# A change to a kernel

A Trainium2 kernel in raw Bass. Each change is traced through the code before it is run; then its result is given, and at the end why.

## The inputs

From the reference program:

~~~python
D_MODEL = 1024
BATCH = 1
SEQ = 1024
DEPTH = 1
DEC_BATCH = 1
DEC_SEQ = 64
PAST_LEN = 512
CHUNK = 64
Q_BLOCK = 128
H_FOX = 8
HD_FOX = 64
D_FOX = H_FOX * HD_FOX
D_CONV = 512
CONV_WIDTH = 31
CONV_STATE = CONV_WIDTH - 1
H_MEM = 4
HD_MEM = 128
D_MEM = H_MEM * HD_MEM
N_MEM = 256
N_BRANCH = 3
PEER_HEADS = 8
PEER_NKEYS = 128
PEER_N = PEER_NKEYS * PEER_NKEYS
PEER_DK = 256
PEER_TOPK = 16
PEER_TOK_BLOCK = 128
EPS = 1e-6
OFF_Q = 0
OFF_K = OFF_Q + D_FOX
OFF_V = OFF_K + D_FOX
OFF_F = OFF_V + D_FOX
OFF_GLU = OFF_F + H_FOX
OFF_MQ = OFF_GLU + 2 * D_CONV
OFF_G = OFF_MQ + D_MEM
IN_COLS = OFF_G + N_BRANCH * D_MODEL
kernel_name = 'fox_conformer_memory_peer_stream_step'
_drawn_inputs = setup_inputs
def setup_inputs(seed: int = 0) -> dict:
    key = jax.random.key(seed)
    ks = iter(jax.random.split(key, 40))
    def nrm(shape, scale):
        return jax.random.normal(next(ks), shape, jnp.float32) * scale
    def gain(shape):
        return 1.0 + nrm(shape, 0.05)
    L = DEPTH
    return {
        'x_prompt': nrm((BATCH, SEQ, D_MODEL), 1.0),
        'x_sample': nrm((DEC_BATCH, DEC_SEQ, D_MODEL), 1.0),
        'mem_prompt': nrm((BATCH, N_MEM, D_MODEL), 1.0),
        'cache_fox_k': nrm((L, DEC_BATCH, PAST_LEN, H_FOX, HD_FOX), 1.0),
        'cache_fox_v': nrm((L, DEC_BATCH, PAST_LEN, H_FOX, HD_FOX), 1.0),
        'cache_fox_logf': jax.nn.log_sigmoid(2.5 + nrm((L, DEC_BATCH, PAST_LEN, H_FOX), 0.5)),
        'cache_conv': nrm((L, DEC_BATCH, CONV_STATE, D_CONV), 0.5),
        'cache_mem_k': nrm((L, DEC_BATCH, N_MEM, H_MEM, HD_MEM), 1.0),
        'cache_mem_v': nrm((L, DEC_BATCH, N_MEM, H_MEM, HD_MEM), 1.0),
        'norm1_w': gain((L, D_MODEL)),
        'w_in': nrm((L, D_MODEL, IN_COLS), D_MODEL ** -0.5),
        'b_forget': 2.5 + nrm((L, H_FOX), 0.5),
        'fox_q_norm': gain((L, HD_FOX)),
        'fox_k_norm': gain((L, HD_FOX)),
        'w_fox_o': nrm((L, D_FOX, D_MODEL), D_FOX ** -0.5),
        'w_dw': nrm((L, CONV_WIDTH, D_CONV), CONV_WIDTH ** -0.5),
        'b_dw': nrm((L, D_CONV), 0.02),
        'conv_ln_w': gain((L, D_CONV)),
        'conv_ln_b': nrm((L, D_CONV), 0.02),
        'w_conv_o': nrm((L, D_CONV, D_MODEL), D_CONV ** -0.5),
        'mem_norm_w': gain((L, D_MODEL)),
        'w_mem_kv': nrm((L, D_MODEL, 2 * D_MEM), D_MODEL ** -0.5),
        'mem_q_norm': gain((L, HD_MEM)),
        'mem_k_norm': gain((L, HD_MEM)),
        'w_mem_o': nrm((L, D_MEM, D_MODEL), D_MEM ** -0.5),
        'w_out': nrm((L, D_MODEL, D_MODEL), D_MODEL ** -0.5),
        'norm2_w': gain((L, D_MODEL)),
        'peer_w_q': nrm((L, D_MODEL, PEER_HEADS * PEER_DK), D_MODEL ** -0.5),
        'peer_keys1': nrm((L, PEER_HEADS, PEER_NKEYS, PEER_DK // 2), (PEER_DK // 2) ** -0.5),
        'peer_keys2': nrm((L, PEER_HEADS, PEER_NKEYS, PEER_DK // 2), (PEER_DK // 2) ** -0.5),
        'peer_u': nrm((L, PEER_N, D_MODEL), D_MODEL ** -0.5),
        'peer_v': nrm((L, PEER_N, D_MODEL), 0.3),
    }
def setup_inputs(seed=0):
    import zlib
    import numpy as np
    out = dict(_drawn_inputs(seed))
    spreads = {}
    factors = {'cache_fox_logf': 21.532,
     'fox_q_norm': 4.113,
     'b_dw': 2.803,
     'conv_ln_b': 4.258,
     'mem_q_norm': 7.335}
    for name, (base, spread) in spreads.items():
        noise = np.random.default_rng([zlib.crc32(name.encode()), seed]).standard_normal(out[name].shape)
        drawn = base * np.exp(spread * noise) if base else spread * noise
        out[name] = __import__('jax').numpy.asarray(drawn.astype(out[name].dtype))
    for name, factor in factors.items():
        out[name] = (out[name] * factor).astype(out[name].dtype)
    return out
~~~

## The kernel

This version passes the check below. Parts that the changes do not touch are left out, as marked.

~~~python
from contextlib import ExitStack
import concourse.bass as bass
from concourse import mybir
F32 = mybir.dt.float32
F32R = mybir.dt.float32r
U32 = mybir.dt.uint32
ALU = mybir.AluOpType
ACT = mybir.ActivationFunctionType
AX = mybir.AxisListType.X
P = 128
D = 1024
KC = D // P
SEQ = 1024
NT = SEQ // P
SAM = 64
SAMPLE = NT
# ... lines 17 to 25 left out
NH, NK, TOPK = 8, 128, 16
# ... lines 27 to 93 left out
    def __init__(self, chunk, at, j=0):
        self.chunk, self.at, self.j = chunk, at, j
# ... lines 96 to 102 left out
        elif name in ("ga", "gb"):
# ... lines 104 to 110 left out
        before = groups[:i]
# ... lines 112 to 116 left out
def front(nc, io, scr, c, head_qT, head_kT):
# ... lines 118 to 124 left out
    with Phase(nc, "front") as p:
        xh, xl = (p.sb(f"x_T_{n}", [P, KC, SEQ + SAM], F32R) for n in ("upper", "lower"))
        wh, wl = ([p.sb(f"w_{n}{b}", [P, KC, BANK], F32R) for b in range(2)] for n in ("upper", "lower"))
        p.side = "right"
        raw = p.sb("w_raw", [P, KC, BANK])
        p.side = None
        fw, fh, fl = p.sb("f_w", [P, KC, HF]), p.sb("f_upper", [P, KC, HF], F32R), p.sb("f_lower", [P, KC, HF], F32R)
        y = p.sb("x_and_conv_y", [P, 2, CONV_OUT])
        x = [y[:, b, 0:D] for b in range(2)]
        with nc.sbuf_tensor("front_mem_T_upper", [P, KC, NMEM], F32R) as mh, nc.sbuf_tensor("front_mem_T_lower", [P, KC, NMEM], F32R) as ml:
# ... lines 135 to 165 left out
        s_raw, s_wh, s_wl = p.sems("w_in_sbuf", KC), p.sem("w_upper"), p.sem("w_lower")
# ... lines 167 to 199 left out
        with nc.Block() as block:
            @block.sync
            def _(sp):
# ... lines 203 to 205 left out
                def load_w(ci):
                    name = IN_CHUNKS[ci]
                    if ci:
                        sp.wait_ge(s_wl, S0 + KC * ci)
                    src = (io["w_mem_kv"][0, :, (name == "mv") * BANK:((name == "mv") + 1) * BANK] if name in ("mk", "mv")
                           else io["w_in"][0, :, column[name]:column[name] + BANK])
                    for k in range(KC):
# ... lines 213 to 232 left out
                def store(g):
                    if g.kind in ("copy", "gate"):
# ... lines 235 to 238 left out
                        elif g.chunk == "v":
                            dst = v_s if g.at == SAMPLE else v_p[g.at]
# ... lines 241 to 244 left out
                    elif g.chunk in ("k", "mk"):
                        sp.wait_ge(s_norm, S0 + g.norm + 1)
                        dst = mem_k[g.at] if g.chunk == "mk" else k_s if g.at == SAMPLE else k_p[g.at]
# ... lines 248 to 256 left out
                def store_norm_turned(g):
# ... lines 258 to 264 left out
                    else:
                        at = SEQ + PAST if g.at == SAMPLE else t0
# ... lines 267 to 284 left out
                def load_first():
# ... lines 286 to 289 left out
                    sp.wait_ge(s_wl, S0 + KC * len(IN_CHUNKS))
# ... lines 291 to 334 left out
            def _(pool):
# ... lines 336 to 342 left out
                for ci in range(len(IN_CHUNKS)):
# ... lines 344 to 346 left out
                    for k in range(KC):
                        pool.wait_ge(s_raw[k], S0 + 16 * (ci + 1))
                        pool.tensor_copy(wh[b][:, k, :], raw[:, k, :]).then_inc(s_wh, 1)
                        pool.wait_ge(s_wh, S0 + KC * ci + k + 1)
# ... lines 351 to 357 left out
            def _(pe):
# ... lines 359 to 361 left out
                def turn_x(xi):
# ... lines 363 to 366 left out
                    for k in range(KC):
# ... lines 368 to 379 left out
                def group(g):
# ... lines 381 to 387 left out
                    for k in range(KC):
                        if g.i == first[g.chunk] and g.kind != "f":
                            pe.wait_ge(s_wl, S0 + KC * ci + k + 1)
                        for m, (xpart, part) in enumerate((("upper", "upper"), ("upper", "lower"), ("lower", "upper"))):
                            xs = xh if xpart == "upper" else xl
                            if g.kind in ("ga", "gb", "f"):
# ... lines 394 to 397 left out
                                ins = pe.matmul(out, w, xs[:, k, t0:t0 + n], start=(k == 0 and m == 0), stop=(k == KC - 1 and m == 2))
                            else:
                                xi = NT + 1 + g.at if g.chunk in ("mk", "mv") else g.at
                                xs = turned_x(xi, xpart)
                                ins = pe.matmul(pC[0:g.rows, bank, :], xs[:, k, :], (wh if part == "upper" else wl)[b][:, k, :],
                                                start=(k == 0 and m == 0), stop=(k == KC - 1 and m == 2))
# ... lines 404 to 461 left out
            def _(act):
# ... lines 463 to 469 left out
                def upper(xi):
# ... lines 471 to 477 left out
                    for k in range(KC):
# ... lines 479 to 518 left out
                def keep_turned(ti, n):
                    act.wait_ge(s_turn, S0 + ti + 1)
                    if ti >= 2:
                        act.wait_ge(s_tout[ti % 2], S0 + 32 * (ti // 2))
                    act.activation(stage[:, ti % 2, :, 0:n], pT[:, turned_of(ti), :].rearrange("p (h t) -> p h t", t=P)[:, :, 0:n], ACT.Copy)\
                       .then_inc(s_turnk, 1)
# ... lines 525 to 530 left out
                for g in groups:
                    if g.i - TURN_LAG - 1 >= 0 and groups[g.i - TURN_LAG - 1].kind == "norm":
                        o = groups[g.i - TURN_LAG - 1]
                        keep_turned(turn_index[o.i], o.rows)
                    if 0 <= g.i - first["ga"] - 1 < CACHED:
                        keep_turned(MEMS + g.i - first["ga"] - 1, P)
# ... lines 537 to 539 left out
                for g in norm_groups[-TURN_LAG - 1:]:
                    keep_turned(turn_index[g.i], g.rows)
            @block.vector
            def _(dve):
# ... lines 544 to 552 left out
                def lower(xi):
# ... lines 554 to 556 left out
                    for k in range(KC):
# ... lines 558 to 681 left out
class Unit:
    def __init__(self, n):
# ... lines 684 to 689 left out
        sample = self.tile == SAMPLE
# ... lines 691 to 700 left out
        self.first, self.last = self.tile in (0, 4, SAMPLE), self.tile in (3, 7, SAMPLE)
# ... lines 702 to 705 left out
        self.at, self.cols = units[0].q_at, sum(v.rows for v in units)
# ... lines 707 to 711 left out
    step = -FOX_AHEAD
    for u in units:
        step = max(step, u.n - (FOX_AHEAD if u.fox else MEM_AHEAD))
        u.step, u.col_at = step, u.n % COLUMNS
        u.banks = [2 * (u.n % 2), 2 * (u.n % 2) + 1] if u.fox else [u.n % 4]
        u.slot, u.at = (u.n % PROBS, 0) if u.fox else (u.n // 2 % PROBS, u.n % 2 * BANK)
        before = units[:u.n]
# ... lines 719 to 728 left out
def blocks_at(n, spans):
    head, tile = n // (NT + 1), n % (NT + 1)
    now = []
    if 4 <= tile < SAMPLE and head < HF + HM:
        s = spans[3 * head]
        now.append((s, [b for b in range(len(s.blocks)) if b * 4 // len(s.blocks) == tile - 4]))
    for h, place in ((head, tile - SAMPLE), (head - 1, tile + 1)):
# ... lines 736 to 892 left out
                        if u.step + 1 == n:
                            scaled(u)
                    for u in units:
                        if u.step == n:
                            exps(u)
            @block.vector
            def _(dve):
                def maxes(u):
                    k = u.col_at
                    dve.wait_ge(s_scores, S0 + u.n + 1)
                    dve.wait_ge(s_exp, S0 + max(0, u.n - COLUMNS + 1))
                    if u.fox:
                        own = scores_of(u)[:, u.keys - u.rows:u.keys]
                        dve.tensor_tensor(own, own, c.causal[0:u.rows, 0:u.rows], ALU.add).then_inc(s_masked, 1)
                        dve.wait_ge(s_masked, S0 + u.n + 1)
                    dve.tensor_reduce(top[0:u.rows, k:k + 1], scores_of(u), AX, ALU.max, negate=True).then_inc(s_max, 1)
                def row_scale(u):
                    k = u.col_at
                    dve.wait_ge(s_exp, S0 + u.n + 1)
                    o = u.n - COLUMNS
                    if o >= FOX_UNITS:
                        dve.wait_ge(s_mscaled, S0 + o - FOX_UNITS + 1)
                    elif o >= 0:
                        dve.wait_ge(s_scaled, S0 + o + 1)
                    dve.reciprocal(inv[0:u.rows, k:k + 1], total[0:u.rows, k:k + 1]).then_inc(s_inv, 1)
                def out(s):
                    dve.wait_ge(s_sums, S0 + s.n + 1)
                    if s.fox:
                        mine = slice(s.b * DF, (s.b + 1) * DF)
                        dve.tensor_copy(foxT[mine, s.h // 2, s.at:s.at + s.cols], O[mine, s.n % 2, 0:s.cols]).then_inc(s_o, 1)
                    else:
                        dve.tensor_copy(memT[:, s.h, s.at:s.at + s.cols], O[:, s.n % 2, 0:s.cols]).then_inc(s_o, 1)
                for n in range(-FOX_AHEAD, END):
                    if 0 <= n < UNITS:
                        keep(dve, lambda dst, src: dve.tensor_copy(dst, src), units[n], 1)
                    for u in units:
                        if u.step + 1 == n:
                            row_scale(u)
                    for u in units:
                        if u.step == n:
                            maxes(u)
                    for s, some in blocks_at(n, spans):
                        if len(s.blocks) - 1 in some:
                            out(s)
U_RING, V_RING = 8, 8
GROUP = 4
# ... lines 939 to 945 stand in the diff
def tile_of(n):
    return min(n // (NH * TOPK), SAMPLE)
def head_of(n):
    if n < NH * TOPK * NT:
        return n // TOPK, n % TOPK
    n -= NH * TOPK * NT
    return NH * NT + n // (TOPK // 2), n % (TOPK // 2)
def head_end(H):
    return TOPK * (H + 1) if H < NH * NT else NH * TOPK * NT + TOPK // 2 * (H - NH * NT + 1)
def tile_end(t):
    return head_end(NH * (t + 1) - 1)
class Weights:
    def __init__(self, phase, name, source):
        self.source, self.pieces = source, source.shape[0] // P
        self.buf = phase.sb(name, [P, self.pieces, source.shape[1]])
        self.ready = phase.sem(f"{name}_in_sbuf")
    def load(self, sp):
        for k in range(self.pieces):
            sp.dma_start(self.buf[:, k, :], self.source[k * P:(k + 1) * P, :]).then_inc(self.ready, 16)
    def wait(self, eng):
        eng.wait_ge(self.ready, S0 + 16 * self.pieces)
class Late:
    def __init__(self, nc, io, p, first_head):
        self.p = p
        sb = p.sb
        self.h2, self.h2T, self.x2 = sb("h2", [P, D]), sb("h2_T", [P, KC, P]), [sb("x2_0", [P, D])]
        self.keysT = sb("keys_T", [P, 2 * NH, NK])
        self.stats, self.mv, self.std, self.rstd = sb("ln_stats", [P, 6]), sb("ln_mean_var", [P, 2]), sb("ln_std", [P, 1]), sb("ln_scale", [P, 1])
        self.ss, self.root, self.inv = sb("x2_sum", [P, 1]), sb("x2_root", [P, 1]), sb("x2_scale", [P, 1])
        self.idx, self.g = sb("expert_idx", [P, HEADS_AHEAD, TOPK], U32), sb("expert_gate", [P, HEADS_AHEAD, TOPK])
        self.twins = sb("twin_identity", [P, SAM])
        self.twin_idx, self.twin_g = sb("twin_idx", [P, HEADS_AHEAD, TOPK // 2], U32), sb("twin_gate", [P, HEADS_AHEAD, TOPK // 2])
        self.dots, self.gl, self.wt = (sb(n, [P, COLS]) for n in ("dots", "gelu", "weights"))
        self.qs, self.qT = sb("q", [P, 2 * NK]), sb("q_T", [P, 2, P])
        self.top, self.topi, self.topf = sb("side_top", [P, 2, TOPK]), sb("side_idx", [P, 2, TOPK], U32), sb("side_idx_f", [P, 2, TOPK])
        self.hot = sb("one_hot", [P, 2 * TOPK * TOPK])
        self.best, self.pos = sb("best", [P, TOPK]), sb("best_pos", [P, TOPK], U32)
        self.split, self.splitf = sb("pos_split", [P, 2, TOPK], U32), sb("pos_split_f", [P, 2, TOPK])
        self.pick, self.iota = sb("picked", [P, 2 * TOPK]), sb("iota", [P, TOPK])
        self.ebias, self.ex, self.esum, self.einv = sb("exp_bias", [P, 1]), sb("exps", [P, TOPK]), sb("exp_sum", [P, 1]), sb("exp_scale", [P, 1])
        with Lent(nc, None) as lent:
            self.foxT, self.memT = lent.sb("fox_T", [P, DC // P, SEQ + SAM]), lent.sb("mem_T", [P, HM, SEQ + SAM])
            lent.sem = p.sem
            self.w_branch = {n: Weights(lent, f"w_{n}_o", io[f"w_{n}_o"][0]) for n in ("fox", "mem", "conv")}
        self.u = [sb(f"u_rows{k}", [P, D]) for k in range(U_RING)]
        self.v = [sb(f"v_rows{k}", [P, D]) for k in range(V_RING)]
        self.x2.append(sb("x2_1", [P, D]))
        self.mT, self.gain = sb("merged_T", [P, KC, P]), sb("norm2_gain", [P, D])
# ... lines 994 to 998 left out
        half = NH // 2 * 2 * NK
        self.w_out = Weights(p, "w_out", io["w_out"][0])
        self.w_q = [Weights(p, "w_q_low", io["peer_w_q"][0][:, 0:half])]
        with Lent(nc, "right") as lent:
# ... lines 1003 to 1005 left out
            self.mT0, self.gain0 = lent.sb("merged_T_0", [P, KC, P]), lent.sb("norm2_gain_0", [P, D])
        self.w_q.append(Weights(p, "w_q_high", io["peer_w_q"][0][:, half:2 * half]))
def merge_and_experts(nc, io, scr, c, L, p):
# ... lines 1009 to 1012 left out
    cand, crest = hot[:, 0:TOPK * TOPK], hot[:, TOPK * TOPK:]
# ... lines 1014 to 1040 left out
    with nc.Block() as block:
        @block.sync
        def _(sp):
            def load_y(t):
                n, at = TILE_ROWS[t], SEQ + HIST if t == SAMPLE else t * P
                sp.wait_ge(s_yturn, S0 + max(0, t - 1))
                sp.dma_start(y[t % 2][:, :, 0:n], scr["y"].rearrange("j p t -> p j t")[:, :, at:at + n]).then_inc(s_yin[t % 2], 16)
            def load_gates(r):
                t, br = r // 3, r % 3
                if t <= SAMPLE:
# ... lines 1051 to 1053 left out
            def load_x(t):
                halves = [io["x_sample"][0]] * 2 if t == SAMPLE else [x_p[t, 0:SAM, :], x_p[t, SAM:P, :]]
# ... lines 1056 to 1058 left out
            for s, (name, dst) in enumerate((("peer_keys1", h2), ("peer_keys2", x2[0]))):
                sp.dma_start(dst[:].rearrange("p (h d) -> p h d", h=NH), io[name][0].rearrange("h k d -> k h d")).then_inc(s_keys, 16)
            load_gates(0)
            load_gates(1)
            load_y(1)
            L.w_out.load(sp)
            sp.dma_start(L.gain0[:], io["norm2_w"][0].partition_broadcast(P)).then_inc(s_gain, 16)
            L.w_q[0].load(sp)
            sp.wait_ge(s_kturn, S0 + NH)
            load_x(0)
            for t in range(NT + 1):
                n = TILE_ROWS[t]
                for br in range(3):
                    load_gates(3 * t + br + 2)
                if t + 2 <= SAMPLE:
                    load_y(t + 2)
                if t:
                    sp.wait_ge(s_merged, S0 + t + 1)
                    sp.dma_start(scr["m"][t, 0:n, :], m[t % 2][0:n, :]).then_inc(s_mout[t % 2], 16)
                if t == SAMPLE:
                    sp.dma_start(scr["m"][t, n:P, :], m[t % 2][0:n, :]).then_inc(s_mout[t % 2], 16)
            sp.wait_ge(s_mout[0], S0 + 16 * (NT // 2 + 1))
            sp.wait_ge(s_mout[1], S0 + 16 * (NT // 2))
            def load_merged(t):
                sp.wait_ge(s_hturn, S0 + t)
                sp.wait_ge(s_place, S0 + t)
                sp.dma_start(h2[:], scr["m"][t]).then_inc(s_m, 16)
            load_merged(1)
            L.w_q[1].load(sp)
            sp.dma_start(gain[:], io["norm2_w"][0].partition_broadcast(P)).then_inc(s_gain, 16)
            load_x(1)
            for t in range(1, NT):
                load_merged(t + 1)
                sp.wait_ge(s_y, S0 + t)
                sp.dma_start(y_p[t - 1], x2[(t - 1) % 2][:]).then_inc(s_yout, 16)
                sp.wait_ge(s_yout, S0 + 16 * t)
                load_x(t + 1)
            sp.wait_ge(s_y, S0 + NT)
            sp.dma_start(y_p[NT - 1], x2[(NT - 1) % 2][:]).then_inc(s_yout, 16)
            sp.wait_ge(s_y, S0 + NT + 1)
            sp.dma_start(io["y_sample"][0], x2[SAMPLE % 2][0:SAM, :]).then_inc(s_yout, 16)
            sp.wait_ge(s_yout, S0 + 16 * (NT + 1))
        @block.gpsimd
        def _(pool):
            pool.iota(iota[:], pattern=[[1, TOPK]], base=0, channel_multiplier=0,
                      allow_small_or_imprecise_dtypes=True).then_inc(s_iota, 1)
            pool.wait_ge(s_prod, S0 + HALVES)
# ... lines 1106 to 1112 stand in the diff
                        if H >= NH * NT:
                            pool.wait_ge(s_tidx, S0 + 2 * (H - NH * NT + 1))
                        else:
                            pool.wait_ge(s_done, S0 + H + 1)
                    if n >= U_RING:
# ... lines 1118 to 1129 stand in the diff
                if h == 0:
                    pe.wait_ge(s_keys, S0 + 32)
                if h >= 2:
                    pe.wait_ge(s_kkeep, S0 + h - 1)
                for s, src in enumerate((h2, x2[0])):
                    ins = pe.transpose(pH[:, h % 2, s * P:(s + 1) * P], src[:, h * P:(h + 1) * P], c.ident[:])
                ins.then_inc(s_kturn, 1)
            def turn_y(t):
                n = TILE_ROWS[t]
                pe.wait_ge(s_yin[t % 2], S0 + 16 * (t // 2 + 1))
                pe.wait_ge(s_yn, S0 + t)
                for j in range(CT):
                    ins = pe.transpose(pY[0:n, j * P:(j + 1) * P], y[t % 2][:, j, 0:n], c.ident[:])
                ins.then_inc(s_yturn, 1)
            def turn_yn(t):
                n = TILE_ROWS[t]
                pe.wait_ge(s_yn, S0 + t + 1)
                pe.wait_ge(s_silu, S0 + t)
                for k in range(BK):
                    ins = pe.transpose(pYT[:, k * P:k * P + n], yn[0:n, k * P:(k + 1) * P], c.ident[0:n, 0:n])
                ins.then_inc(s_ynT, 1)
            def product(t, br):
                n = TILE_ROWS[t]
                name = ("fox", "mem", "conv")[br]
                lhs = convT[:, :, 0:n] if br == 2 else (L.memT if br else L.foxT)[:, :, t * P:t * P + n]
                if br == 2:
                    pe.wait_ge(s_silu, S0 + t + 1)
                for h in range(2):
                    pe.wait_ge(s_used, S0 + max(0, 6 * t + 2 * br + h - 1))
                    for k in range(BK):
                        ins = pe.matmul(pP[0:n, h, :], lhs[:, k, :], L.w_branch[name].buf[:, k, h * BANK:(h + 1) * BANK],
                                        start=(k == 0), stop=(k == BK - 1))
                    ins.then_inc(s_prod, 1)
            def turn_merged(t):
                if t:
                    pe.wait_ge(s_m, S0 + 16 * t)
                else:
                    pe.wait_ge(s_merged, S0 + 1)
                    pe.wait_ge(s_kkeep, S0 + NH)
                pe.wait_ge(s_hT, S0 + t)
                src = h2 if t else m[0]
                for k in range(KC):
                    ins = pe.transpose(pH[:, k // 4, (k % 4) * P:(k % 4 + 1) * P], src[:, k * P:(k + 1) * P], c.ident[:])
                ins.then_inc(s_mturn, 1)
            def project_out(t, i):
                if i == 0:
                    if t == 0:
                        L.w_out.wait(pe)
                    pe.wait_ge(s_mT, S0 + t + 1)
                h, k = i // KC, i % KC
                ins = pe.matmul(pH[:, h, :], (mT if t else L.mT0)[:, k, :], L.w_out.buf[:, k, h * BANK:(h + 1) * BANK], start=(k == 0), stop=(k == KC - 1))
                if i == 2 * KC - 1:
                    ins.then_inc(s_outp, 1)
            def turn_h2(t):
                pe.wait_ge(s_h2, S0 + t + 1)
                for k in range(KC):
                    ins = pe.transpose(pH[:, k // 4, (k % 4) * P:(k % 4 + 1) * P], h2[:, k * P:(k + 1) * P], c.ident[:])
                ins.then_inc(s_hturn, 1)
            def query(R):
                wq = L.w_q[R % NH // 4]
                if R in (0, 4):
                    wq.wait(pe)
                pe.wait_ge(s_hT, S0 + R // NH + 1)
                pe.wait_ge(s_qtk, S0 + R)
                pe.wait_ge(s_qk, S0 + R)
                for k in range(KC):
                    ins = pe.matmul(pQ[:, 0, 0:2 * NK], h2T[:, k, :], wq.buf[:, k, R % 4 * 2 * NK:(R % 4 + 1) * 2 * NK],
                                    start=(k == 0), stop=(k == KC - 1))
                ins.then_inc(s_q, 1)
            def turn_query(R):
                pe.wait_ge(s_qk, S0 + R + 1)
                pe.wait_ge(s_qtk, S0 + R)
                for s in range(2):
                    ins = pe.transpose(pQ[:, 0, (2 + s) * P:(3 + s) * P], qs[:, s * NK:(s + 1) * NK], c.ident[:])
                ins.then_inc(s_qt, 1)
            def score(R):
                pe.wait_ge(s_qtk, S0 + R + 1)
                if R:
                    pe.wait_ge(s_route, S0 + ROUTE * (R - 1) + SCORES_READ)
                for s in range(2):
                    ins = pe.matmul(pS[:, 0, s * NK:(s + 1) * NK], qT[:, s, :], keysT[:, 2 * (R % NH) + s, :], start=True, stop=True)
                ins.then_inc(s_sc, 1)
            turn_y(0)
            for w in L.w_branch.values():
                w.wait(pe)
            for t in range(NT + 1):
                for br in range(3):
                    product(t, br)
                    if br == 0:
                        turn_yn(t)
                    if br == 2 and t < SAMPLE:
                        turn_y(t + 1)
                    if (t, br) == (1, 0):
                        turn_merged(0)
                    elif (t, br) == (1, 1):
                        for i in range(KC):
                            project_out(0, i)
                    elif (t, br) == (1, 2):
                        for i in range(KC, 2 * KC):
                            project_out(0, i)
                    elif (t, br) == (2, 0):
                        turn_h2(0)
                    elif (t, br) == (2, 1):
                        query(0)
                    elif (t, br) == (2, 2):
                        turn_query(0)
                    elif (t, br) == (3, 0):
                        score(0)
                        query(1)
                    elif (t, br) == (3, 1):
                        turn_query(1)
                    elif (t, br) == (4, 1):
                        score(1)
                        query(2)
                    elif (t, br) == (4, 2):
                        turn_query(2)
                    elif (t, br) == (7, 1):
                        score(2)
            query(3)
            turn_query(3)
# ... lines 1250 to 1268 stand in the diff
                if t and at == 0:
                    pe.wait_ge(s_tile, S0 + t)
                rows = SAM if t == SAMPLE else P
                pe.wait_ge(s_diag, S0 + n + 1)
                pe.wait_ge(s_v[n % V_RING], 16 * (n // V_RING + 1))
                for h in range(2):
                    ins = pe.matmul(acc[0:rows, h, :], diag[n % DIAGS][:, 0:rows], v[n % V_RING][:, h * BANK:(h + 1) * BANK],
                                    start=(at == 0), stop=(n == tile_end(t) - 1), skip_group_check=True)
                ins.then_inc(s_sum, 1)
        @block.scalar
        def _(act):
            for h in range(NH):
                act.wait_ge(s_kturn, S0 + h + 1)
                act.activation(keysT[:, 2 * h:2 * h + 2, :], pH[:, h % 2, 0:2 * P].rearrange("p (s k) -> p s k", s=2), ACT.Copy)\
                   .then_inc(s_kkeep, 1)
            act.wait_ge(s_twins, S0 + 1)
            def root_y(t):
                n = TILE_ROWS[t]
                act.wait_ge(s_ln, S0 + 2 * t + 2)
                act.wait_ge(s_rstd, S0 + t)
                act.activation(std[0:n, :], mv[0:n, 1:2], ACT.Sqrt, bias=c.eps[0:n, 0:1]).then_inc(s_std, 1)
            def silu(t):
                n = TILE_ROWS[t]
                act.wait_ge(s_ynT, S0 + t + 1)
                act.wait_ge(s_prod, S0 + 6 * t)
                for k in range(BK):
                    ins = act.activation(convT[:, k, 0:n], pYT[:, k * P:k * P + n], ACT.Silu,
                                         scale=c.vec[:, V_LNW + k:V_LNW + k + 1], bias=c.vec[:, V_LNB + k:V_LNB + k + 1])
                ins.then_inc(s_silu, 1)
            def keep_merged(t):
                act.wait_ge(s_mturn, S0 + t + 1)
                act.activation((mT if t else L.mT0)[:], pH[:].rearrange("p a (k t) -> p (a k) t", t=P), ACT.Copy).then_inc(s_mT, 1)
            def square(t):
                act.wait_ge(s_x2, S0 + t + 1)
                act.wait_ge(s_inv, S0 + t)
                act.activation(h2[:], x2[t % 2][:], ACT.Square, accum_out=ss[:]).then_inc(s_sq, 1)
                act.wait_ge(s_sq, S0 + t + 1)
                act.activation(root[:], ss[:], ACT.Sqrt, scale=1.0 / D, bias=c.eps[:, 0:1]).then_inc(s_root, 1)
            def keep_h2(t):
                act.wait_ge(s_hturn, S0 + t + 1)
                act.wait_ge(s_q, S0 + NH * t)
                act.activation(h2T[:], pH[:].rearrange("p a (k t) -> p (a k) t", t=P), ACT.Copy).then_inc(s_hT, 1)
            def keep_query(R):
                act.wait_ge(s_q, S0 + R + 1)
                act.wait_ge(s_qt, S0 + R)
                act.activation(qs[:], pQ[:, 0, 0:2 * NK], ACT.Copy).then_inc(s_qk, 1)
            def keep_turned(R):
                act.wait_ge(s_qt, S0 + R + 1)
                act.wait_ge(s_sc, S0 + R)
                act.activation(qT[:], pQ[:, 0, 2 * P:4 * P].rearrange("p (s t) -> p s t", s=2), ACT.Copy).then_inc(s_qtk, 1)
# ... lines 1319 to 1322 left out
            def diagonals(G):
                act.wait_ge(s_wt, S0 + G + 1)
                for n in range(GROUP * G, GROUP * (G + 1)):
                    if n >= DIAGS:
                        act.wait_ge(s_sum, S0 + n - DIAGS + 1)
                    rows = SAM if tile_of(n) == SAMPLE else P
                    act.activation(diag[n % DIAGS][:, 0:rows], twins[:] if rows == SAM else c.ident[:], ACT.Copy,
                                   scale=wt[:, n % COLS:n % COLS + 1]).then_inc(s_diag, 1)
            def gelu(G):
                cols = slice(GROUP * G % COLS, GROUP * G % COLS + GROUP)
                act.wait_ge(s_dot, S0 + GROUP * (G + 1))
                act.activation(gl[:, cols], dots[:, cols], ACT.Gelu).then_inc(s_gelu, 1)
            def keep_sum(t):
                act.wait_ge(s_sum, S0 + tile_end(t))
                act.wait_ge(s_y, S0 + t)
                act.activation(tile_sum[:], acc[:].rearrange("p a n -> p (a n)"), ACT.Copy).then_inc(s_tile, 1)
            root_y(0)
            for t in range(NT + 1):
                silu(t)
                if t == 1:
                    keep_merged(0)
                elif t == 2:
                    keep_h2(0)
                    keep_query(0)
                elif t == 3:
                    keep_query(1)
                    keep_turned(1)
                elif t == 4:
                    keep_query(2)
                if t < SAMPLE:
                    root_y(t + 1)
                if t == 1:
                    square(0)
                elif t == 2:
                    keep_turned(0)
                elif t == 4:
                    keep_turned(2)
                    exps(0)
                elif t == 7:
                    exps(1)
            keep_query(3)
            for G in range(STEPS // GROUP):
                n = GROUP * G
                t, (H, j) = tile_of(n), head_of(n)
                h = H - NH * t
                if t and n == tile_end(t - 1) + 2 * GROUP:
                    keep_sum(t - 1)
                if G:
                    diagonals(G - 1)
                gelu(G)
                if t < SAMPLE:
                    if j == 4:
# ... lines 1375 to 1393 stand in the diff
        @block.vector
        def _(dve):
            dve.wait_ge(s_iota, S0 + 1)
            dve.tensor_tensor(twins[:], c.ident[:, 0:SAM], c.ident[:, SAM:P], ALU.add).then_inc(s_twins, 1)
            s = Chain(dve, s_route)
            sides = [pS[:, 0, i * NK:(i + 1) * NK] for i in range(2)]
            pairs = lambda ap: ap.rearrange("p (m a) -> p m a", a=TOPK)
            def route(R, piece):
                a = R % HEADS_AHEAD
                if piece == 0:
                    dve.wait_ge(s_sc, S0 + R + 1)
                    for i in range(2):
                        s.step(dve.max(top[:, i, 0:8], sides[i]))
                elif piece in (1, 2):
                    i = piece - 1
                    s.wait()
                    s.step(dve.match_replace(rep[:, i, :], top[:, i, 0:8], sides[i], LOWEST))
                    s.step(dve.max_index(topi[:, i, 0:8], top[:, i, 0:8], sides[i]))
                elif piece == 3:
                    s.wait()
                    for i in range(2):
                        s.step(dve.max(top[:, i, 8:16], rep[:, i, :]))
                elif piece == 4:
                    s.wait()
                    for i in range(2):
                        s.step(dve.max_index(topi[:, i, 8:16], top[:, i, 8:16], rep[:, i, :]))
                elif piece == 5:
                    s.wait()
                    s.step(dve.tensor_copy(topf[:], topi[:]))
                    s.step(dve.tensor_tensor(pairs(cand), top[:, 0, :].unsqueeze(2).broadcast_to([P, TOPK, TOPK]),
                                             top[:, 1, :].unsqueeze(1).broadcast_to([P, TOPK, TOPK]), ALU.add))
                elif piece == 6:
                    s.wait()
                    dve.wait_ge(s_ex, S0 + R)
                    s.step(dve.max(best[:, 0:8], cand))
                elif piece == 7:
                    s.wait()
                    s.step(dve.match_replace(crest, best[:, 0:8], cand, LOWEST))
                    s.step(dve.max_index(pos[:, 0:8], best[:, 0:8], cand))
                elif piece == 8:
                    s.wait()
                    s.step(dve.max(best[:, 8:16], crest))
                    s.wait()
                    dve.tensor_scalar(ebias[:], best[:, 0:1], -1.0, None, ALU.mult).then_inc(s_eb, 1)
                elif piece == 9:
                    s.wait()
                    s.step(dve.max_index(pos[:, 8:16], best[:, 8:16], crest))
                elif piece == 10:
                    s.wait()
                    s.step(dve.tensor_scalar(split[:, 0, :], pos[:], 4, None, ALU.logical_shift_right))
                    s.step(dve.tensor_scalar(split[:, 1, :], pos[:], TOPK - 1, None, ALU.bitwise_and))
# ... lines 1445 to 1447 left out
                elif piece == 12:
                    s.wait()
                    s.step(dve.tensor_tensor(pairs(hot[:]), splitf[:].rearrange("p s j -> p (s j)").unsqueeze(2).broadcast_to([P, 2 * TOPK, TOPK]),
                                             iota[:].unsqueeze(1).broadcast_to([P, 2 * TOPK, TOPK]), ALU.is_equal))
                elif piece == 13:
                    s.wait()
                    hot4 = hot[:].rearrange("p (s j a) -> p s j a", s=2, a=TOPK)
                    s.step(dve.tensor_tensor(hot4, hot4, topf[:].unsqueeze(2).broadcast_to([P, 2, TOPK, TOPK]), ALU.mult))
# ... lines 1456 to 1458 left out
                elif piece == 15:
# ... lines 1460 to 1462 left out
                    dve.scalar_tensor_tensor(idx[:, a, :], pick[:, 0:TOPK], float(NK), pick[:, TOPK:], ALU.mult, ALU.add).then_inc(s_done, 1)
                    assert s.taken == ROUTE * (R + 1), s.taken
                    if R >= NH * NT:
                        dve.wait_ge(s_done, S0 + R + 1)
                        halves(twin_idx[:, a, :], idx[:, a, :], s_tidx)
            def halves(dst, src, done):
                half = TOPK // 2
                dve.tensor_copy(dst[0:SAM], src[0:SAM, 0:half]).then_inc(done, 1)
                dve.tensor_copy(dst[SAM:P], src[SAM:P, half:]).then_inc(done, 1)
            def gate(R):
# ... lines 1473 to 1477 left out
                if R >= NH * NT:
# ... lines 1479 to 1500 left out
            def total(t):
                rows = SAM if t == SAMPLE else P
                if t == SAMPLE:
# ... lines 1504 to 1506 left out
                rows_sum = acc[0:rows, :, :].rearrange("p a n -> p (a n)") if t == SAMPLE else tile_sum[:]
# ... lines 1508 to 1512 left out
            def weights(G):
                H, j = head_of(GROUP * G)
                cols = slice(GROUP * G % COLS, GROUP * G % COLS + GROUP)
                if j == 0:
                    if H >= NH * NT:
                        dve.wait_ge(s_tg, S0 + 2 * (H - NH * NT + 1))
                    else:
                        dve.wait_ge(s_gate, S0 + H + 1)
                gates = (twin_g if H >= NH * NT else g)[:, H % HEADS_AHEAD, j:j + GROUP]
# ... lines 1522 to 1535 left out
            sums = Chain(dve, s_msum)
            def gated(t, br):
                n, r = TILE_ROWS[t], 3 * t + br
                if br == 0 and t >= 2:
                    if t == 2:
                        dve.wait_ge(s_mturn, S0 + 1)
                    else:
                        dve.wait_ge(s_mout[t % 2], S0 + 16 * (t // 2 - (t % 2 == 0)))
                dve.wait_ge(s_gin[r % 2], S0 + 16 * (r // 2 + 1))
                for h in range(2):
                    cols = slice(h * BANK, (h + 1) * BANK)
                    gate_of, dst = gates[r % 2][0:n, cols], m[t % 2][0:n, cols]
                    dve.wait_ge(s_prod, S0 + 2 * r + h + 1)
                    dve.tensor_tensor(gate_of if br else dst, pP[0:n, h, :], gate_of, ALU.mult).then_inc(s_used, 1)
                    dve.wait_ge(s_used, S0 + 2 * r + h + 1)
                    if br:
                        sums.link(dve.tensor_tensor(dst, dst, gate_of, ALU.add))
                    behind(2 * r + h)
                dve.sem_inc(s_gused[r % 2], 1)
                if br == 2:
                    dve.sem_inc(s_merged, 1)
            def behind(e):
                if 20 <= e < 36:
                    route(0, e - 20)
                elif 36 <= e < 52:
                    if e == 36:
                        gate(0)
                    route(1, e - 36)
            norm_y(0)
            for t in range(NT + 1):
                for br in range(3):
                    gated(t, br)
                if t < SAMPLE:
                    norm_y(t + 1)
                if t == 1:
                    residual(0)
                    normed(0)
            for n in range(STEPS):
                t, (H, j) = tile_of(n), head_of(n)
                h = H - NH * t
                if n == (tile_end(t - 1) if t else 0):
                    place(t)
                dot(n)
                if n % GROUP == 1 and n > GROUP:
                    weights(n // GROUP - 1)
                if t < SAMPLE:
# ... lines 1582 to 1588 stand in the diff
                else:
                    if H + 2 < HEADS:
                        route(H + 2, 2 * j)
                        route(H + 2, 2 * j + 1)
                    if j == 4 and H + 1 < HEADS:
                        gate(H + 1)
                if t and n == tile_end(t - 1) + 14:
                    total(t - 1)
            weights(STEPS // GROUP - 1)
            total(SAMPLE)
OUTS = (("y_prompt", (1, SEQ, D)), ("y_sample", (1, SAM, D)),
        ("fox_k_prompt", (1, 1, SEQ, HF, DF)), ("fox_v_prompt", (1, 1, SEQ, HF, DF)), ("fox_logf_prompt", (1, 1, SEQ, HF)),
        ("conv_prompt", (1, 1, HIST, DC)),
        ("mem_k_prompt", (1, 1, NMEM, HM, DM)), ("mem_v_prompt", (1, 1, NMEM, HM, DM)),
        ("fox_k_sample", (1, 1, SAM, HF, DF)), ("fox_v_sample", (1, 1, SAM, HF, DF)), ("fox_logf_sample", (1, 1, SAM, HF)),
        ("conv_sample", (1, 1, HIST, DC)))
class Constants:
    pass
def build(nc, io):
    scr = {name: nc.dram_tensor(f"scr_{name}", shape, F32).ap() for name, shape in (
        ("qT", (HF, DF + 2, TOK)), ("kT", (HF, DF + 2, PAST + TOK)),
        ("mqT", (HM, DM, TOK)), ("mkT", (2, HM, DM, NMEM)), ("gates", (NT + 1, P, GATES)),
        ("y", (CT, P, CONV_OUT)), ("m", (NT + 1, P, D)))}
    with ExitStack() as stack:
        c = Constants()
        c.ident = stack.enter_context(nc.sbuf_tensor("identity", [P, P], F32))
        c.vec = stack.enter_context(nc.sbuf_tensor("feature_vectors", [P, V_ROWS], F32))
        c.causal = stack.enter_context(nc.sbuf_tensor("causal_mask", [P, P], F32))
        c.eps = stack.enter_context(nc.sbuf_tensor("eps", [P, 1], F32))
        with Lent(nc, "right") as lent:
            first_head = lent.sb("first_q_T", [P, SEQ + SAM]), lent.sb("first_k_T", [P, SEQ + PAST + SAM])
        front(nc, io, scr, c, *first_head)
        with Phase(nc, "late") as p:
            late = Late(nc, io, p, first_head)
            attention(nc, io, scr, c, late)
            merge_and_experts(nc, io, scr, c, late, p)
INS = ("x_prompt", "x_sample", "mem_prompt", "cache_fox_k", "cache_fox_v", "cache_fox_logf", "cache_conv",
       "cache_mem_k", "cache_mem_v", "norm1_w", "w_in", "b_forget", "fox_q_norm", "fox_k_norm", "w_fox_o",
       "w_dw", "b_dw", "conv_ln_w", "conv_ln_b", "w_conv_o", "mem_norm_w", "w_mem_kv", "mem_q_norm", "mem_k_norm",
       "w_mem_o", "w_out", "norm2_w", "peer_w_q", "peer_keys1", "peer_keys2", "peer_u", "peer_v")
def kernel(**inputs):
    import numpy as _np
    import concourse.bacc as _bacc
    from concourse import mybir as _mybir
    from concourse.bass_utils import run_bass_kernel_spmd as _run
    nc = _bacc.Bacc("TRN2", target_bir_lowering=False, num_devices=1)
# ... lines 1635 to 1644 left out
~~~

## The check

Each version is built for the chip and then run in the instruction-level simulator with its race detector on. The run must end, and the outputs must be finite and agree with the reference within bounds. A version can fail by a data race, a semaphore race, a deadlock, NaN or inf, wrong values, a read of memory that it has not written, or a refusal by the build. The simulator fills memory that was never written with NaN and refuses most reads of bytes that still belong to an earlier tile.

## Change 1, to the kernel above

~~~diff
--- before.py
+++ after.py
@@ -939,7 +939,7 @@
 COLS = 32
 DIAGS = 8
 HEADS_AHEAD = 4
-V_LAG = 12
+V_LAG, V_LAG_LAST = 12, 5
 STEPS = NH * TOPK * NT + NH * TOPK // 2
 HEADS = NH * (NT + 1)
 ROUTE, SCORES_READ = 23, 6
@@ -1106,7 +1106,8 @@
             def rows_of(n):
                 H, j = head_of(n)
                 return (twin_idx if H >= NH * NT else idx)[:, H % HEADS_AHEAD, j:j + 1]
-            for n in range(STEPS + V_LAG):
+            m = 0
+            for n in range(STEPS + V_LAG_LAST):
                 if n < STEPS:
                     H, j = head_of(n)
                     if j == 0:
@@ -1118,12 +1119,13 @@
                         pool.wait_ge(s_dot, S0 + n - U_RING + 1)
                     pool.indirect_dma_start(u[n % U_RING][:], None, io["peer_u"][0],
                                             bass.IndirectOffsetOnAxis(ap=rows_of(n), axis=0)).then_inc(s_u[n % U_RING], 16)
-                m = n - V_LAG
-                if m >= 0:
+                lag = max(V_LAG_LAST, min(V_LAG, (STEPS - n) // 4 + V_LAG_LAST))
+                while m <= n - lag:
                     if m >= V_RING:
                         pool.wait_ge(s_sum, S0 + m - V_RING + 1)
                     pool.indirect_dma_start(v[m % V_RING][:], None, io["peer_v"][0],
                                             bass.IndirectOffsetOnAxis(ap=rows_of(m), axis=0)).then_inc(s_v[m % V_RING], 16)
+                    m += 1
         @block.tensor
         def _(pe):
             for h in range(NH):
@@ -1250,19 +1252,41 @@
             for n in range(STEPS):
                 t, (H, j) = tile_of(n), head_of(n)
                 at = n - (tile_end(t - 1) if t else 0)
-                step = j if t < SAMPLE else 2 * j
-                if H + 3 < HEADS and step == 2:
-                    score(H + 3)
-                elif H + 4 < HEADS and step == (6 if H else 10):
-                    query(H + 4)
-                elif H + 4 < HEADS and step == (12 if H else 15):
-                    turn_query(H + 4)
+                if t == SAMPLE:
+                    if j == 0 and H + 4 < HEADS:
+                        score(H + 4)
+                    elif j == 3 and H + 5 < HEADS:
+                        turn_query(H + 5)
+                    elif j == 7 and H + 6 < HEADS:
+                        query(H + 6)
+                elif H == NH * NT - 1:
+                    if j == 3:
+                        turn_query(H + 4)
+                    elif j == 7:
+                        query(H + 5)
+                    elif j == 8:
+                        score(H + 4)
+                    elif j == 11:
+                        turn_query(H + 5)
+                    elif j == 15:
+                        query(H + 6)
+                else:
+                    if H == 0 and j == 2:
+                        score(3)
+                    elif j == (2 if H else 6):
+                        query(H + 4)
+                    elif j == (8 if H else 11):
+                        turn_query(H + 4)
+                    elif j == 14:
+                        score(H + 4)
+                    elif j == 15 and H == NH * NT - 2:
+                        query(H + 5)
                 if t < SAMPLE:
                     if at == 2:
                         turn_merged(t + 1)
-                    elif 8 <= at < 8 + 6 * KC and at % 3 == 2:
-                        project_out(t + 1, (at - 8) // 3)
-                    elif at == 4 * TOPK + 1:
+                    elif 5 <= at < 5 + 6 * KC and at % 3 == 2:
+                        project_out(t + 1, (at - 5) // 3)
+                    elif at == 4 * TOPK - 4:
                         turn_h2(t + 1)
                 if n == 0:
                     pe.wait_ge(s_used, S0 + HALVES)
@@ -1375,19 +1399,25 @@
                         keep_turned(H + 3)
                     elif j == 12:
                         exps(H + 2)
+                    if (h, j) == (0, 12):
+                        keep_merged(t + 1)
+                    if H == NH * NT - 1:
+                        if j == 8:
+                            keep_query(H + 4)
+                        elif j == 12:
+                            keep_turned(H + 4)
+                    elif j == 12:
                         keep_query(H + 4)
-                    if (h, j) == (0, 8):
-                        keep_merged(t + 1)
-                    elif (h, j) == (4, 0):
+                    if (h, j) == (4, 0):
                         square(t + 1)
                     elif (h, j) == (4, 8):
                         keep_h2(t + 1)
                 else:
-                    if j == 0 and h and H + 3 < HEADS:
-                        keep_query(H + 3)
+                    if j == 0 and H + 4 < HEADS:
+                        keep_query(H + 4)
                     elif j == 4:
-                        if H + 3 < HEADS:
-                            keep_turned(H + 3)
+                        if H + 4 < HEADS:
+                            keep_turned(H + 4)
                         if H + 2 < HEADS:
                             exps(H + 2)
             diagonals(STEPS // GROUP - 1)
@@ -1582,7 +1612,7 @@
                     route(H + 2, j)
                     if j == 8:
                         gate(H + 1)
-                    if (h, j) == (3, 14):
+                    if (h, j) == (4, 0):
                         residual(t + 1)
                     elif (h, j) == (4, 6):
                         normed(t + 1)
~~~

### Trace

1. Hunks in order.
 - Constant `V_LAG_LAST` = 5.
 - Pool: the `peer_v` gather index `m` becomes a running counter with a shrinking lag; touches `v`, `s_v`, `s_sum`, `idx`/`twin_idx`.
 - PE: `score`, `query`, `turn_query` move (`pS`, `pQ`, `s_sc`, `s_q`, `s_qt`); `project_out` starts at `at` 5, `turn_h2` at 60 (`pH`).
 - ACT: `keep_merged` moves to (0,12); `keep_query`/`keep_turned` are rearranged around H = 63 (`qs`, `qT`, `mT`).
 - DVE: `residual` moves from (3,14) to (4,0).

2. Is every V row gathered once? STEPS = 1024+64 = 1088. At n=12, lag 12 gives m=0. At n=1060, 28//4+5 = 12. At n=1061, 27//4+5 = 11, so m=1049 and 1050 both go. At n=1087, lag 5 reaches m=1082; the last n=1092 reaches 1087. Every m from 0 to 1087 appears once and in order, so the per-slot `s_v` targets still match. Each reuse keeps `s_sum >= m-7`.

3. Can the shorter lag block Pool? At n=1087, m=1082 needs s_sum 1075, meaning sum(1074). Its weights (group 1072..1075) follow dot(1077), whose row was issued long before. Sum(1074) also needs V row 1074, already issued. No cycle. The index rows for m were covered by the head wait at an earlier n.

4. Is every query complete on PE? Before the loop come query(3) and turn_query(3). H=0: score 3 (j=2), query 4 (6), turn 4 (11), score 4 (14). H=1..62: query H+4 at 2, turn at 8, score at 14; H=62 adds query 67 at 15. H=63: turn 67 (3), query 68 (7), score 67 (8), turn 68 (11), query 69 (15). H=64: score 68, turn 69, query 70. H=65: score 69, turn 70, query 71. H=66: score 70, turn 71. H=67: score 71. Complete and in order.

5. Does ACT match? H=0 j=4 turned 3, j=12 query 4; H=62: turned 65, query 66. H=63: turned 66 (4), query 67 (8), turned 67 (12). H=64: query 68 (0), turned 68 (4); H=67: query 71, turned 71. The `H + 4 < HEADS` guards stop there. Each counter rises by one per R, as the waits expect.

6. Does score(H+4) at j=14 deadlock? It waits for keep_turned(H+4), ACT step 16H+20. That follows diagonals up to n=16H+19, which need s_sum 16H+12; PE has completed 16H+14 sums. gelu there needs dot 16H+23; Pool reaches that row after V row 16H+10, s_sum 16H+3. It also waits for six steps of route(H+3), DVE n=16H+18. All are reachable. turn_query at j=8 waits for ACT 16H+12: s_sum 16H+4 against 16H+8. This closes with slack.

7. What of the turn into the sample tile?
 - query(67) at n=1007 needs keep_turned(66), ACT 1012: s_sum 1004.
 - turn(67) at 1011 needs ACT 1016: s_sum 1008.
 - query(68) at 1015 needs ACT 1020: s_sum 1012.
 - score(67) at 1016 needs route(66) piece 2, DVE 1025. Weights there need the gelu of ACT 1020. Pool at 1024 needs s_sum 1005.
 - turn(68) at 1019 needs ACT 1024: s_sum 1016.
 - query(69) at 1023 needs ACT 1028: s_sum 1020.

 All hold.

8. score(68) at n=1024 waits for route(67) piece 2, DVE 1033. Weights at 1033 need the gelu of ACT 1028, whose diagonals need s_sum 1020. keep_turned(68) there needs turn(68) and score(67), both issued. Then sum(1024) waits for s_tile 8: keep_sum(7) at ACT 1032 needs s_sum 1024, exactly what PE has supplied. turn(69) at 1027 needs ACT 1032: diagonals need 1024. query(70) at 1031 needs ACT 1036: 1028; its gelu needs dot 1039, past total(7) at 1038, whose keep_sum ran at ACT 1032. The pattern repeats every eight steps up to score(71) at 1048, which needs DVE 1057 and the gelu of ACT 1052, s_sum 1044. No cycle.

9. `project_out` at at=5 waits for `s_mT`, now ACT step 12. Diagonals 8..11 need s_sum base+4; PE has base+5. The margin is one, but it suffices. exps before it needs route piece 8 at DVE 8. The gelu needs dot base+15, past total(t-1) at 14, which depends on keep_sum at ACT 8, needing only s_sum base. Indices: at=5 gives i=0, at=50 gives i=15, all sixteen.

10. `turn_h2` at 60 waits for `s_h2`, normed at DVE 70. That needs square at ACT 64: diagonals to 63 need s_sum base+56; PE has base+60. residual at DVE 64 needs `s_outp` from at=50. Weights at 69 need the gelu of ACT 64, issued before square. Route piece 6 at 70 needs exps of ACT 60. Reachable. The next query at at=66 waits for keep_h2 at ACT 72: diagonals need base+64, PE has base+66. keep_h2 needs s_q 8(t+1); query(8t+7) went at at=50.

11. Are the banks safe? `pQ`: query(R) waits for s_qk R and s_qtk R, so both reads of R-1 are over; turn waits for s_qk R+1. `qT` is rewritten only after s_sc R, `qs` after s_qt R. `pS`: score(R) waits for all six steps that read `sides` (pieces 0, 1, 2). `pH`: transposes wait for s_hT, projection waits for s_mT, turn_h2 waits for s_h2, which follows residual on DVE. `h2T` is guarded by s_q. These are completion semaphores attached to engine instructions, which the Trainium skill's PSUM page requires of a producer.

12. The bodies of `place`, `residual`, `normed`, `total` and the index-reuse wait of route piece 15 are left out. If the last waits for the sums or gathers of head R-4, step 1047 (R=68) needs sums to 1032, which PE has before its score(69) wait. Operands and shapes are unchanged; no space is added.

13. Weighing: no fault is found. The riskiest new access is score(R) overwriting the single `pS` bank earlier, closed by `pe.wait_ge(s_route, S0 + ROUTE * (R - 1) + SCORES_READ)`; the tightest liveness margins (s_sum base+4 and 1024) hold. The forecast is that the version passes, with the unprinted waits as the remaining doubt.

Verdict before the run: it passes the check (chance of passing: 84 in 100).

### Result

The version passed the check. It also gave the right result on a Trainium2 chip.

## Why change 1 passed

A near version deadlocked:

~~~text
DeadlockException: Deadlock detected!
simulate(): machine quiescent with 14 timeline(s) still parked — deadlock:
  Core 0: ACT waits for PE, PE waits for ACT.
  Core 0: ACT is stuck at I-25021 (EventSemaphore, just before kernel.py:1338): late_q (Sem168) is 5 and must be >= 6. PE I-18956 (Matmult, kernel.py:1198) would add 1, but comes 13 instructions after I-18940, where PE is stuck; 67 more instructions would add to it.
  Core 0: PE is stuck at I-18940 (Matmult, kernel.py:1182): late_mergedT_kept (Sem159) is 2 and must be >= 3. ACT I-25024 (Activation, kernel.py:1324) would add 1, but comes 2 instructions after I-25021, where ACT is stuck; 7 more instructions would add to it.
[cut]
~~~

From that version to this one:

~~~diff
--- before.py
+++ after.py
@@ -1400,4 +1400,6 @@
                     elif j == 12:
                         exps(H + 2)
+                    if (h, j) == (0, 12):
+                        keep_merged(t + 1)
                     if H == NH * NT - 1:
                         if j == 8:
@@ -1407,7 +1409,5 @@
                     elif j == 12:
                         keep_query(H + 4)
-                    if (h, j) == (0, 12):
-                        keep_merged(t + 1)
-                    elif (h, j) == (4, 0):
+                    if (h, j) == (4, 0):
                         square(t + 1)
                     elif (h, j) == (4, 8):
~~~

The place where this order decides is tile 0, head 0. PE now starts `project_out(t + 1, (at - 5) // 3)` at `at` 5, which waits for `s_mT`. For H = 0 the query comes one step later, from `elif j == (2 if H else 6):`. At j = 12 ACT must therefore run `keep_merged(t + 1)` before `keep_query(H + 4)`, because query(4) lies behind the projection on PE's queue. This version places `if (h, j) == (0, 12): keep_merged(t + 1)` ahead of it. ACT then needs only earlier work, including sums 0 to 3 for diagonals 8 to 11, while PE has issued sums 0 to 4.

The near version had the two calls in the other order. Its message fits with S0 = 1, a value inferred from the message: `late_q` at 5 means queries 0 to 3 are done, and 6 asks for query(4). `late_mergedT_kept` at 2 means only keep_merged(0) is done, and 3 asks for keep_merged(1). ACT sat in keep_query(4), PE in project_out(1, 0), and each one's increment came later on the other's queue.

In later tiles `query(H + 4)` is at j = 2, before the projection, so this pair could not block there. The rule comes from the code and the message: of two in-order queues that wait for each other, at least one must issue what the other waits for before it waits itself.

The trace in hindsight. Step 9 decided most of it: it names the moved wait at `at` 5, ACT step 12 and the margin of one sum, and its numbers recount. It lists diagonals, exps and gelu ahead of `keep_merged`, but never says that `keep_query(4)` must come after it, nor does it use step 4's entry that query(4) sits at j = 6 for H = 0. That order is the one the near version broke, so the closure is incomplete.

Step 12 rests on left-out lines, the bodies and the reuse wait of route piece 15. The simulator pass settles that these cause no deadlock or race it detects; the chip's right result is a separate observation.

To carry over. When a PE step that waits on ACT is moved earlier, list every ACT call ahead of the awaited one in its iteration, and check that each one's PE producer is issued before the moved wait, separately for the first head where its schedule differs.
